# A change to a kernel

A Trainium2 kernel in raw Bass. Each change is traced through the code before it is run; then its result is given, and at the end why.

## The inputs

From the reference program:

~~~python
D_MODEL = 1024
BATCH = 1
SEQ = 512
DEPTH = 2
DEC_BATCH = 8
DEC_SEQ = 8
PAST_LEN = 2048
PAGE_SIZE = 128
N_EVEN = (DEPTH + 1) // 2
N_ODD = DEPTH // 2
ALPHA = (2 * DEPTH) ** 0.25
BETA = (8 * DEPTH) ** -0.25
LN_EPS = 1e-5
RMS_EPS = 1e-6
F32 = jnp.float32
A_WIDTH = D_MODEL // 2
POOL_WINDOWS = (2, 4, 8, 16)
A_GROUPS = len(POOL_WINDOWS)
A_GROUP_DIM = A_WIDTH // A_GROUPS
POOL_BUF = max(POOL_WINDOWS) - 1
B_WIDTH = D_MODEL // 2
B_HEADS = 4
B_HEAD_DIM = B_WIDTH // B_HEADS
CHUNK = 128
EVEN_IN = A_WIDTH + 2 * B_WIDTH
C_WIDTH = D_MODEL // 2
C_HEAD_DIM = 64
C_HEADS = C_WIDTH // C_HEAD_DIM
C_DECAY_LORA = 64
C_ICLR_LORA = 64
C_GATE_LORA = 128
C_COLS = 3 * C_WIDTH + C_DECAY_LORA + C_ICLR_LORA + C_GATE_LORA
RWKV_GN_EPS = 64e-5
D_HEADS = 8
D_NOPE = 64
D_ROPE = 32
D_VDIM = 64
Q_LORA = 256
KV_LORA = 128
D_WIDTH = D_HEADS * D_VDIM
D_COLS = Q_LORA + KV_LORA + D_ROPE
ODD_IN = C_COLS + D_COLS
MLA_SCALE = (D_NOPE + D_ROPE) ** -0.5
ROPE_BASE = 10000.0
~~~

The reference program's inputs, by name, type and shape:

~~~text
x_prompt: float32 [1, 512, 1024]
x_sample: float32 [8, 8, 1024]
state_pool_buf: float32 [1, 8, 15, 512]
state_rwkv: float32 [1, 8, 8, 64, 64]
state_shift: float32 [1, 8, 1, 1792]
cache_ckv: float32 [1, 160, 128, 128]
cache_kpe: float32 [1, 160, 128, 32]
page_table: int32 [8, 16]
ln_g: float32 [2, 2, 1024]
ln_b: float32 [2, 2, 1024]
w_in_even: float32 [1, 1024, 1536]
pool_w: float32 [1, 4, 128, 128]
pool_scale: float32 [1, 512]
sgu_ln_g: float32 [1, 512]
sgu_ln_b: float32 [1, 512]
sgu_w: float32 [1, 4, 128, 128]
sgu_b: float32 [1, 4, 128]
w_out_even: float32 [1, 1024, 1024]
w_in_odd: float32 [1, 1024, 2208]
rwkv_mu: float32 [1, 1792]
rwkv_w0: float32 [1, 512]
rwkv_w2: float32 [1, 64, 512]
rwkv_a0: float32 [1, 512]
rwkv_a2: float32 [1, 64, 512]
rwkv_g2: float32 [1, 128, 512]
rwkv_kk: float32 [1, 512]
rwkv_ka: float32 [1, 512]
rwkv_rk: float32 [1, 512]
rwkv_gn_g: float32 [1, 512]
rwkv_gn_b: float32 [1, 512]
mla_gq: float32 [1, 256]
mla_gkv: float32 [1, 128]
mla_wuq: float32 [1, 256, 768]
mla_wuk: float32 [1, 8, 128, 64]
mla_wuv: float32 [1, 8, 128, 64]
w_out_odd: float32 [1, 1024, 1024]
w_router: float32 [1024, 16]
router_bias: float32 [16]
w_gate: float32 [2, 16, 1024, 256]
w_up: float32 [2, 16, 1024, 256]
w_down: float32 [2, 16, 256, 1024]
~~~

## The kernel

This version passes the check below. Parts that the changes do not touch are left out, as marked.

~~~python
from contextlib import ExitStack
import numpy as np
import concourse.bass as bass
from concourse import mybir
ALU = mybir.AluOpType
ACT = mybir.ActivationFunctionType
AX = mybir.AxisListType
F32 = mybir.dt.float32
P = 128
D_MODEL = 1024
KC = D_MODEL // P
SEQ = 512
DEC_B, DEC_T = 8, 8
NS = DEC_B * DEC_T
T = SEQ + NS
ROWS = [P] * (SEQ // P) + [NS]
NT = len(ROWS)
# ... lines 18 to 30 left out
Q_LORA, KV_LORA, D_ROPE, D_NOPE = 256, 128, 32, 64
D_COLS = Q_LORA + KV_LORA + D_ROPE
NH = 8
HD = 64
MLA_SCALE = (D_NOPE + D_ROPE) ** -0.5
PAST = 2048
PAGE = 128
NPG = PAST // PAGE
N_EXP, EPG, NG = 16, 4, 4
# ... lines 40 to 46 left out
NSLOT = 5
def constant_table():
    cols = {}
    parts = []
    at = 0
    def put(name, a):
        nonlocal at
        full = np.zeros((P, a.shape[1]), np.float32)
        full[:a.shape[0]] = a
        cols[name] = (at, a.shape[1])
        at += a.shape[1]
        parts.append(full)
    i = np.arange(P)[:, None]
    t = np.arange(P)[None, :]
    chunk = i // CH == t // CH
    sub = i // SUB == t // SUB
    put("ident", np.eye(P))
    put("lane", i % D_ROPE * 1.0)
    put("cum", np.concatenate([chunk & (i <= t), chunk & (i < t)], 1))
    put("triu", i <= t)
# ... lines 67 to 72 stand in the diff
    sub = i // SUB == t // SUB
    put("ident64", i == t)
    put("mNd", sub & (i < t))
    put("mNo", ~sub & (i < t))
    put("mG2", i < t)
    put("mG3", -1.0 * (i <= t))
    put("mG4", i <= t)
    put("mMd", sub & (i > t))
    put("ofbatch", i // DEC_T == np.arange(DEC_B)[None, :])
    i = np.arange(NS)[:, None]
    t = np.arange(NS)[None, :]
    same = i // DEC_T == t // DEC_T
    put("sNd", same & (i < t))
    put("sG3", -1.0 * (same & (i <= t)))
    put("sG4", same & (i <= t))
    put("sMd", same & (i > t))
    put("scum", np.concatenate([same & (i <= t), same & (i < t)], 1))
    q = np.arange(NS)[:, None] % DEC_T
    b, k = np.arange(DEC_B)[None, :, None], np.arange(NS)[None, None, :]
    seen = (k // DEC_T == b) & (k % DEC_T <= q[:, :, None])
    put("negS", np.where(seen, 0.0, -BIG).reshape(NS, -1))
    corr = np.ones((P, HB, 16))
    for g, w in enumerate(WINDOWS):
        corr[:, g] = (w / np.minimum(w, np.arange(16) + 1.0))[None]
    put("corr", corr.reshape(P, -1))
    put("iota", np.tile(np.arange(N_EXP) - float(N_EXP), (P, 1)))
    put("headof", (np.arange(P)[:, None] // HD == np.arange(P)[None, :] // HD) * 1.0)
    put("headmean", (np.arange(P)[:, None] // HD == np.arange(P)[None, :] // HD) / HD)
    pos = np.concatenate([np.arange(SEQ), PAST + np.tile(np.arange(DEC_T), DEC_B)]).astype(np.float32)
    half = D_ROPE // 2
    inv = (np.float32(10000.0) ** (-np.arange(half, dtype=np.float32) / np.float32(half))).astype(np.float32)
    ang = (pos[:, None] * inv).astype(np.float32)
    cos, sin = np.cos(ang), np.sin(ang)
    pad = np.zeros((NT * P - T, half))
    put("cos", np.concatenate([cos, pad]).reshape(NT, P, half).transpose(1, 0, 2).reshape(P, -1))
    put("sin", np.concatenate([sin, pad]).reshape(NT, P, half).transpose(1, 0, 2).reshape(P, -1))
    rows = np.arange(P) % D_ROPE
    put("cosT", cos.T[rows % half])
    put("sinT", sin.T[rows % half] * np.where(rows < half, -1.0, 1.0)[:, None])
# ... lines 112 to 116 left out
def reserve(name, n=1):
    global N_JOBS
    JOBS[name] = (N_JOBS, n)
    N_JOBS += n
# ... lines 121 to 125 left out
    return [(name, tile, half) for name in names for half in range(2)]
def prompt_pieces(t):
    before = lambda *names: [(name, t - 1, 0) for name in names] if t > 0 else []
    return (halves(t, "MT", "M", "G2", "G3", "G4") + [("tokV", t, 0), ("tokA", t, 0)] + before("S0")
            + halves(t, "N2", "M2") + before("S1") + halves(t, "N4", "M4", "X1", "M8") + before("yS") + halves(t, "X2") + [("tokB", t, 0)] + halves(t, "X3") + before("mean") + [("tokK", t, 0)]
            + halves(t, "Y") + before("square") + [("HT", t, 0), ("H", t, 0), ("HT", t, 1), ("H", t, 1)]
            + halves(t, "G2V") + before("var") + halves(t, "H2T") + before("scale") + halves(t, "Z") + before("gate")
            + halves(t, "TT", "UW", "EQ", "F", "yUV"))
def sample_pieces(t):
    before = lambda *names: [(name, t - 1, 0) for name in names]
    return (halves(t, "MT", "M", "G2", "G3", "G4") + [("tokV", t, 0), ("tokA", t, 0)] + before("S0")
            + halves(t, "N2", "M2") + before("S1") + halves(t, "M4", "X1")
            + [("tokB", t, 0), ("tokK", t, 0)] + before("yS") + halves(t, "X2") + before("mean") + halves(t, "G2V")
            + before("square") + halves(t, "UW") + before("var") + [("WT", t, 0)] + before("scale") + [("EQ", t, 0)]
            + before("gate")
            + [("pT", t, 0), ("yUV", t, 0), ("pt", t, 0), ("mean", t, 0), ("select", t, 0), ("square", t, 0), ("up", t, 0),
               ("up", t, 1), ("var", t, 0), ("up", t, 2), ("up", t, 3), ("scale", t, 0), ("gate", t, 0)])
RECURRENCE = [piece for t in range(SAMPLE) for piece in prompt_pieces(t)] + sample_pieces(SAMPLE)
N_ATT = NH * (SEQ // P)
# ... lines 145 to 151 stand in the diff
PREPARE = ([("c", 0), ("rms", 0), ("c", 1), ("ranks", 0), ("rope", 0), ("c", 2), ("iclr", 0), ("iclr", 1), ("decay", 0),
            ("latents", 0), ("c", 3), ("iclr", 2), ("iclr", 3), ("decay", 1), ("decay", 2), ("dT", 0), ("dT", 1), ("dT", 2),
            ("c", 4), ("dT", 3), ("dT", 4), ("decay", 3), ("decay", 4), ("key", 0), ("c", 5), ("key", 1), ("c", 6),
            ("norm", 0), ("key", 2), ("c", 7), ("norm", 1), ("key", 3), ("c", 8), ("norm", 2), ("bon", 0), ("bon", 1),
            ("c", 9), ("norm", 3), ("cum", 0), ("bon", 2), ("c", 10), ("cum", 2), ("bon", 3), ("cum", 1),
            ("c", 11), ("bonus", 0), ("cum", 3), ("cum", 4), ("c", 12), ("bonus", 1), ("cum", 5), ("cum", 6),
            ("c", 13), ("bonus", 2), ("cum", 7), ("cum", 8), ("bonus", 3), ("cum", 9)])
CUM_ORDER = [at for name, at in PREPARE if name == "cum"]
for layer in range(LAYERS):
    L = f"{layer}."
    if layer % 2 == 0:
        reserve("v", NT)
        reserve("au", 10)
        reserve("mix", NT)
        for g in range(HB - 1):
            reserve(f"u{g + 1}", 2)
            reserve(f"pool{g}", 2)
        reserve(f"pool{HB - 1}", 2)
    else:
        for tile in range(NT):
            reserve(f"xT{tile}", 2)
            if tile > 0:
                reserve(f"dtok{tile - 1}")
        reserve(f"dtok{NT - 1}")
        for name, at in PREPARE:
            if name in PREPARE_JOBS:
                reserve(f"{name}{at}", PREPARE_JOBS[name])
        for name, tile, half in RECURRENCE:
            if name not in OFF_PE:
                reserve(f"{name}{tile}.{half}")
        reserve("qpe", 8)
        reserve("q0a", 2)
        reserve("q0b", 2)
        for u in range(N_ATT + LAG + 2):
            if u < N_ATT:
                reserve(f"S{u}")
                if u % 4 in (1, 2) and u + 4 < N_ATT:
                    reserve(f"q{u // 4 + 1}{'ab'[u % 4 - 1]}", 2)
            if 0 <= u - LAG < N_ATT:
                reserve(f"PT{u - LAG}")
            if 0 <= u - LAG - 1 < N_ATT:
                reserve(f"O{u - LAG - 1}")
            if u - LAG - 2 >= 0 and (u - LAG - 2) % 4 == 3:
                reserve(f"yd{(u - LAG - 2) // 4}")
        reserve("own")
        for b in range(DEC_B + 1):
            if b < DEC_B:
                reserve(f"Sb{b}l", 3)
            if b > 0:
                reserve(f"PTb{b - 1}", 3)
            if b < DEC_B:
                reserve(f"Sb{b}h")
            if b > 0:
# ... lines 205 to 211 stand in the diff
    first, n = JOBS[name]
    assert 0 <= i < n, (name, i)
    return first + i
SPARSE = ["T0", "T1", "GU", "HT", "D0", "D1"]
SPARSE_ORDER = {}
for kind in ("T0", "T1"):
    SPARSE_ORDER[0, kind] = len(SPARSE_ORDER)
for e in range(N_EXP + 1):
    for at, kind in ((e + 1, "T0"), (e + 1, "T1"), (e - 1, "HT"), (e, "GU"), (e - 1, "D0"), (e - 1, "D1")):
        if 0 <= at < N_EXP:
            SPARSE_ORDER[at, kind] = len(SPARSE_ORDER)
def sparse_job(layer, e, kind):
    return job(f"{layer}.e0") + SPARSE_ORDER[e, kind]
def batch_job(b, g):
    return job(f"Sb{b}l", g) if g < 3 else job(f"Sb{b}h", g - 3)
def rec(name, tile, half=0):
    return job(f"{name}{tile}.{half}")
NSPARSE = NSLOT + 6
NXG = 4
# ... lines 231 to 243 left out
for layer in range(LAYERS):
# ... lines 245 to 263 left out
    at, out = 0, {}
# ... lines 265 to 276 left out
        at, n = spec[name]
        out[:a.shape[0], at:at + n] = np.asarray(a).reshape(a.shape[0], n)
    return out
def lay_out(i):
# ... lines 281 to 286 left out
    for r, n in enumerate(LOADED):
        kind, *rest = BLOCKS[n][0]
        if kind in ("ein", "oin") and rest[0] >= (4 if kind == "ein" else 7):
            first, q = (4, rest[0] - 4) if kind == "ein" else (7, rest[0] - 7)
            w = chunks(f("w_in_even" if kind == "ein" else "w_in_odd")[0][:, 256 * first:])[:, 4 * q:4 * q + 4]
            stream[r].reshape(P, 4, 512)[:, :, 0:w.shape[2]] = w
        elif kind in ("ein", "oin"):
            w = chunks(f("w_in_even" if kind == "ein" else "w_in_odd")[0][:, 256 * rest[0]:256 * rest[0] + 256])
            stream[r].reshape(P, KC, 256)[:, :, 0:w.shape[2]] = w
        elif kind == "wout":
# ... lines 297 to 299 left out
        elif kind == "w_gu":
            both = [chunks(f(k)[rest[0], rest[1]])[:, 4 * rest[2]:4 * rest[2] + 4] for k in ("w_gate", "w_up")]
            stream[r] = np.concatenate(both, 2).reshape(P, SLOT)
        else:
            stream[r] = chunks(f(kind)[rest[0], rest[1]]).reshape(P, SLOT)
# ... lines 305 to 362 left out
def program(nc, A, outs):
    ctx = ExitStack()
    with ctx:
        def sb(name, cols, rows=P):
            return ctx.enter_context(nc.sbuf_tensor(name, [rows, cols], F32))
        def sem(name):
            return ctx.enter_context(nc.semaphore(name))
# ... lines 370 to 380 left out
        work = sb("work", WORK)
        def view(t, at, *shape):
            n = int(np.prod(shape))
            v = t[:, at:at + n]
            names = "abcd"[:len(shape)]
            if len(shape) > 1:
                v = v.rearrange(f"p ({' '.join(names)}) -> p {' '.join(names)}", **dict(zip(names, shape)))
            return v
# ... lines 389 to 392 left out
        def c(name, rows=P):
            at, n = CCOL[name]
            return const[0:rows, at:at + n]
# ... lines 396 to 414 left out
        cleared = sem("cleared")
        dve_step = sem("dve_step")
        act_step = sem("act_step")
        ln_var = sem("ln_var")
        ln_std = sem("ln_std")
        ln_affine = sem("ln_affine")
        ln_scaled = sem("ln_scaled")
        ln_done = sem("ln_done")
        stored = sem("stored")
        pooled_ready = sem("pooled_ready")
        vn_var = sem("vn_var")
        vn_std = sem("vn_std")
        vn_ready = sem("vn_ready")
        gated = sem("gated")
        gates_ready = sem("gates_ready")
        sel_ready = sem("sel_ready")
        counted = sem("counted")
        logits_ready = sem("logits_ready")
        scores_ready = sem("scores_ready")
# ... lines 434 to 439 stand in the diff
        silu_done = [sem(f"silu_done{k}") for k in range(LAYERS)]
        y_stored = [[sem(f"y_stored{k}{i}") for i in range(NYS)] for k in range(LAYERS)]
        combined = [sem(f"combined{k}") for k in range(LAYERS)]
        gathered = [[sem(f"gathered{k}{i}") for i in range(NT)] for k in range(LAYERS)]
        rwkv_loaded = sem("rwkv_loaded")
        state_loaded = sem("state_loaded")
        table_loaded = sem("table_loaded")
        kpe_rows = sem("kpe_rows")
        mla_loaded = sem("mla_loaded")
        page_loaded = [sem(f"page_loaded{i}") for i in range(NPGB)]
        gathered_pages = [sem(f"gathered_pages{i}") for i in range(NPGB)]
        state_stored = sem("state_stored")
        pc_begun = sem("pc_begun")
        xs_ready = sem("xs_ready")
        ranks_ready = sem("ranks_ready")
        rms_sum = sem("rms_sum")
        rms_std = sem("rms_std")
        mla_rows = sem("mla_rows")
        ld_ready = sem("ld_ready")
# ... lines 459 to 475 left out
        def bank(n, *shape):
            b = banks[n % NBANK]
            if not shape:
                return b[:, :]
            m = int(np.prod(shape))
            names = "abcd"[:len(shape)]
            v = b[:, 0:m]
            if len(shape) > 1:
                v = v.rearrange(f"p ({' '.join(names)}) -> p {' '.join(names)}", **dict(zip(names, shape)))
            return v
        def claim(pe, n):
            if n >= NBANK:
                pe.wait_ge(emptied[n % NBANK], n // NBANK)
        def done(ins, n):
            ins.then_inc(filled[n % NBANK], 1)
        def take(eng, n):
            eng.wait_ge(filled[n % NBANK], n // NBANK + 1)
        def give(ins, n):
            ins.then_inc(emptied[n % NBANK], 1)
        def landed(eng, first, count):
            for n in range(max(first, first + count - NBANK), first + count):
                eng.wait_ge(emptied[n % NBANK], n // NBANK + 1)
        def landed_all(eng, name):
            landed(eng, *JOBS[name])
        def ejob(layer, e, kind):
            return sparse_job(layer, e, kind)
# ... lines 502 to 566 left out
        score, biased, t0, t1, sel, gates, logit, both = g_
# ... lines 568 to 571 left out
        o += 3 * NT * NG
        s1 = view(work, o, NT)
        s2 = view(work, o + NT, NT)
        row = view(work, o + 2 * NT, NT, 2)
        gate2 = view(work, o + 4 * NT, NT, 2)
        total = view(work, o + 6 * NT, N_EXP)
        o += 6 * NT + N_EXP
        assert o <= 5600, o
        o = 5600
        yg = view(work, o, NT, 2, D_MODEL)
        xg = view(work, o, NXG, D_MODEL)
        o += NXG * D_MODEL
        xgT = view(work, o, 2, KC, P)
        o += 2 * D_MODEL
        yS = view(work, o, NYS, D_MODEL)
        o += NYS * D_MODEL
        hgS = view(work, o, D_EXP)
        hS = view(work, o + D_EXP, 2, D_EXP)
        hTS = view(work, o + 3 * D_EXP, 2, 2, P)
# ... lines 591 to 596 stand in the diff
        xrows = nc.dram_tensor("xrows", [(N_EXP - 1) * P + P * NT, D_MODEL], F32).ap()
        yrows = nc.dram_tensor("yrows", [N_EXP * P, D_MODEL], F32).ap()
        o = 0
        rw_at = o
        o += RW_W
        stateS = view(work, o, 4, DEC_B, HD)
        o += 4 * DEC_B * HD
        assert o <= 2 * NPG * P + 512 + NH * NS, o
        o = 2 * NPG * P + 512 + NH * NS
        cqT = view(work, o, 2, T)
        o += 2 * T
        ckvT = view(work, o, T)
        o += T
        kpeT = view(work, o, T)
        o += T
        ckv = view(work, o, NT, KV_LORA)
        o += NT * KV_LORA
        xs_at = o
        xs = view(work, o, CT, T)
# ... lines 616 to 642 left out
        def rw(name, *shape, rows=slice(0, P)):
            return view(work, rw_at + RW[name][0], *shape)[rows]
# ... lines 645 to 736 left out
        def _(sp):
            def load(n, last_job):
                if last_job is not None:
                    take(sp, last_job)
                if BLOCKS[n][0][0] != "scratch":
                    sp.dma_start(slot(n, SLOT), A["stream"][ROW_AT[n]]).then_inc(slot_loaded[n % NSLOT], 16)
            def load_spare(layer, j):
                sp.dma_start(sparse_slot(layer, j, SLOT), A["stream"][ROW_AT[FIRST_EXPERT_BLOCK[layer] + j]])\
                    .then_inc(spare_loaded[layer][j % NSPARSE], 16)
            n = 0
            while n < len(BLOCKS):
                key = BLOCKS[n][0]
                if n == 4:
                    sp.dma_start(const[:, :], A["const"]).then_inc(const_loaded, 16)
                if n == 5:
                    sp.dma_start(x_t[:, :], A["x"]).then_inc(x_loaded, 16)
                if key[0] == "wout" and key[1:] == (1, 0):
                    sp.wait_ge(table_loaded, 32)
                    landed(sp, rec("gate", SAMPLE) - NBANK + 1, NBANK)
                    for b in range(DEC_B):
                        ids = page_ids(sp, b, range(0, SP_PAGES))
                        pages_free(sp, b)
                        load_pages(sp, b, ids, page_loaded)
                if key[0] in ("w_gu", "w_down") and n - NSLOT >= FIRST_EXPERT_BLOCK[key[1]]:
                    layer = key[1]
                    rest = range(n, FIRST_EXPERT_BLOCK[layer] + 3 * N_EXP)
                    take(sp, job(f"{layer}.p{NT - 1}"))
                    for j in (NSLOT, NSLOT + 1):
                        load_spare(layer, j)
                    flag = is_crowded(sp, layer)
                    with sp.If(flag > 0):
                        for m in rest:
                            load(m, BLOCKS[m - NSLOT][1])
                    with sp.Else():
                        sp.wait_ge(scattered[layer], 32 * NT)
                        for j in range(NSLOT + 2, 3 * N_EXP):
                            if j >= NSPARSE:
                                take(sp, ejob(layer, (j - NSPARSE) // 3, "D1" if (j - NSPARSE) % 3 == 2 else "GU"))
                            load_spare(layer, j)
                    n = rest.stop
                    continue
                load(n, BLOCKS[n - NSLOT][1] if n >= NSLOT else None)
                n += 1
        @block.gpsimd
        def _(pool):
            def ln_params(k):
                pool.dma_start(lnp[:, :], A["ln"][k].partition_broadcast(P)).then_inc(ln_loaded, 16)
            def pool_mixture(layer):
                pool.wait_ge(rows_cleared, 16)
                pool.wait_ge(early_rows, layer + 1)
                for tile in range(NT):
                    if tile == BATCHES[1][0]:
                        pool.wait_ge(rows_ready, layer + 1)
                    r = ROWS[tile]
                    for k in range(2):
                        pool.indirect_dma_start(
                            out=xrows, out_offset=bass.IndirectOffsetOnAxis(ap=rowi[0:r, 2 * tile + k:2 * tile + k + 1], axis=0),
                            in_=x[0:r, tile, :], in_offset=None).then_inc(scattered[layer], 16)
# ... lines 795 to 892 left out
        def _(pe):
# ... lines 894 to 903 left out
            def mixture(layer):
                L = f"{layer}."
                def half_output(half, tile):
                    w = [weights(pe, ("wout", layer, 2 * half + q)) for q in range(2)]
                    n = job(f"{L}{'op'[half]}{tile}")
                    claim(pe, n)
                    for k in range(KC):
                        i = pe.matmul(bank(n)[0:ROWS[tile], :], cat[:, k, tok(tile)],
                                      slot(w[k // 4], 4, 512)[:, k % 4, :], start=(k == 0), stop=(k == KC - 1))
                    done(i, n)
                def router_logits(tile):
                    n = job(f"{L}rt{tile}")
                    if tile == 0:
                        pe.wait_ge(router_loaded, 32)
                    landed(pe, job(f"{L}mT{tile}"), 2)
                    claim(pe, n)
                    for k in range(KC):
                        i = pe.matmul(bank(n)[0:ROWS[tile], 0:N_EXP], xT[:, k, tok(tile)], wr[:, k, :],
                                      start=(k == 0), stop=(k == KC - 1))
                    done(i, n)
                def rows_before(batch):
                    n = job(f"{L}pos{batch}")
                    pos = bank(n, 3, N_EXP)
                    pe.wait_ge(counted, 2 * layer + batch + 1)
                    claim(pe, n)
                    at = work[:, both_at + N_EXP * 3 * batch:both_at + N_EXP * 3 * batch + 3 * N_EXP]
# ... lines 930 to 935 stand in the diff
                    elif kind == "p":
                        half_output(1, at)
                    elif kind == "mT":
# ... lines 939 to 944 stand in the diff
                with pe.If(flag > 0):
                    every_expert(layer)
                with pe.Else():
# ... lines 948 to 954 stand in the diff
                        for k in range(4):
                            i = pe.transpose(bank(n, 4, P)[:, k, :], xg[:, e % NXG, P * (4 * g + k):P * (4 * g + k + 1)], ident)
                        done(i, n)
                def hidden(e):
                    for q in range(2):
                        sparse_weights(pe, layer, 3 * e + q)
                    landed(pe, ejob(layer, e, "T0"), 2)
                    n = ejob(layer, e, "GU")
                    claim(pe, n)
                    for k in range(KC):
                        i = pe.matmul(bank(n), xgT[:, e % 2, k, :],
                                      sparse_slot(layer, 3 * e + k // 4, 4, 512)[:, k % 4, :],
                                      start=(k == 0), stop=(k == KC - 1))
                    done(i, n)
                def turn_hidden(e):
                    landed(pe, ejob(layer, e, "GU"), 1)
                    n = ejob(layer, e, "HT")
                    claim(pe, n)
                    for k in range(2):
# ... lines 974 to 996 left out
            def every_expert(layer):
                L = f"{layer}."
                for j in (NSLOT, NSLOT + 1):
                    pe.wait_ge(spare_loaded[layer][j], 16)
                for e in range(N_EXP):
                    w = [weights(pe, ("w_gu", layer, e, q)) for q in range(2)]
                    for m in range(2):
                        for s, (a, nn) in enumerate(SPLITS):
                            for u in range(2):
                                n = job(f"{L}e{e}", 4 * m + 2 * s + u)
# ... lines 1007 to 1013 left out
                    landed(pe, job(f"{L}e{e}"), 8)
                    for half in range(2):
                        for tile in range(NT):
                            n = job(f"{L}e{e}", 8 + NT * half + tile)
# ... lines 1018 to 1145 left out
            def recurrence(name, tile, half):
# ... lines 1147 to 1152 left out
                rows = [slice(HD * s, HD * s + HD) for s in range(2)]
# ... lines 1154 to 1167 left out
                if name in products:
# ... lines 1169 to 1171 left out
                    for j in range(4):
                        for s, k in (crossed if prompt else [(0, 0), (1, 0)]):
                            i = pe.matmul(bank(n + s, 4, HD)[chunks[k], j, :], a[rows[s], j, at(k)], b[rows[s], j, at(k)],
# ... lines 1175 to 1216 left out
                elif name == "EQ":
                    landed(pe, rec("UW", tile, 0), 2)
                    landed(pe, rec("G3", tile, 0), 2)
                    if prompt:
# ... lines 1221 to 1223 left out
                        for j in range(4):
                            for k, s in crossed:
                                i = pe.matmul(bank(n + k, 4, 2, HD)[rows[s], j], d["W"][chunks[k], s, j, :],
# ... lines 1227 to 1229 left out
                    else:
                        claim(pe, n)
                        for j in range(4):
                            for s in range(2):
                                i = pe.matmul(bank(n, 4, HD)[rows[s], j], d["W"][0:r, s, j, :], d["G3"][0:r, s, j, :],
                                              start=True, stop=True)
                        done(i, n)
                elif name in ("F", "yUV"):
# ... lines 1238 to 1248 left out
                    for j in range(4):
                        for at_, (a, b) in enumerate(terms):
                            for k, s in crossed:
                                rc = chunks[k]
                                i = pe.matmul(bank(n + k, 4, HD)[rows[s], j], d[a][rc, s, j, :], d[b][rc, s, j, :],
# ... lines 1254 to 1256 left out
                elif name in ("S0", "S1"):
# ... lines 1258 to 1266 left out
                    for j in range(4):
                        for p0 in rows:
# ... lines 1269 to 1271 left out
                elif name == "yS":
# ... lines 1273 to 1275 left out
                    for j in range(4):
                        for k in range(2):
                            for p0 in rows:
# ... lines 1279 to 1296 left out
                elif name == "WT":
                    claim(pe, n)
                    for j in range(4):
                        for s, p0 in enumerate(rows):
# ... lines 1301 to 1303 left out
                elif name == "pT":
# ... lines 1305 to 1308 left out
                    for j in range(4):
                        for b in range(DEC_B):
                            for p0 in rows:
# ... lines 1312 to 1320 left out
                elif name == "up":
# ... lines 1322 to 1325 left out
                    for s, p0 in enumerate(rows):
# ... lines 1327 to 1332 left out
            def latent_attention():
# ... lines 1334 to 1423 left out
                def batch_values(b):
                    landed_all(pe, f"PTb{b}")
# ... lines 1426 to 1462 left out
        def _(act):
# ... lines 1464 to 1467 left out
            def copy_xT(name, tile):
                for g in range(2):
                    n = job(name, g)
                    take(act, n)
                    give(act.copy(xT[:, 4 * g:4 * g + 4, tok(tile)], bank(n, 4, P)[:, :, 0:ROWS[tile]]), n)
            def norm(k, tile):
                i, r = NT * k + tile, ROWS[tile]
                act.wait_ge(ln_var, i + 1)
                act.activation(rstd[0:r, tile:tile + 1], rstd[0:r, tile:tile + 1], ACT.Sqrt).then_inc(ln_std, 1)
                act.wait_ge(ln_affine, i + 1)
                act.activation(x[0:r, tile, :], acc[0:r, tile, :], ACT.Identity, bias=nmr[0:r, tile:tile + 1],
                               scale=rstd[0:r, tile:tile + 1]).then_inc(ln_scaled, 1)
            def router_scores(layer, batch):
                a, b = BATCHES[batch]
                act.wait_ge(logits_ready, 2 * layer + batch + 1)
                act.activation(score[:, a:b, :], logit[:, a:b, :], ACT.Sigmoid).then_inc(scores_ready, 1)
            def mixture(layer):
                L = f"{layer}."
                for tile in range(NT):
                    norm(2 * layer, tile)
                    if tile == 3:
# ... lines 1489 to 1494 stand in the diff
                        for m in range(2):
                            for s, (a, nn) in enumerate(SPLITS):
                                n = job(f"{L}e{e}", 4 * m + 2 * s)
                                take(act, n)
                                give(act.activation(hg[:, e % 2, m, a:a + nn], bank(n)[:, 0:nn], ACT.Silu), n)
                with act.Else():
# ... lines 1501 to 1507 stand in the diff
                            n = ejob(layer, e + 1, "T0")
                            take(act, n)
                            give(act.copy(xgT[:, (e + 1) % 2, 0:4, :], bank(n, 4, P)), n)
                        if e > 0:
                            n = ejob(layer, e - 1, "HT")
                            take(act, n)
                            give(act.copy(hTS[:, (e - 1) % 2, :, :], bank(n, 2, P)), n)
                        if 0 <= e < N_EXP:
                            n = ejob(layer, e, "GU")
                            take(act, n)
                            if e > 0:
                                landed(act, ejob(layer, e - 1, "GU"), 1)
                            act.activation(hgS, bank(n)[:, 0:D_EXP], ACT.Silu).then_inc(silu_done[layer], 1)
                            if e + NXG < N_EXP:
                                take(act, ejob(layer, e, "T1"))
                                load_rows(e + NXG)
                        if e > 0:
                            n = ejob(layer, e - 1, "D0")
                            if e - 1 >= NYS:
                                act.wait_ge(y_stored[layer][(e - 1) % NYS], 16 * ((e - 1) // NYS))
                            take(act, n)
                            give(act.copy(yS[:, (e - 1) % NYS, 0:512], bank(n)), n)
# ... lines 1530 to 1552 left out
            def latent_rows(tile):
# ... lines 1554 to 1556 left out
                give(act.copy(pd[0:r, tile, :], bank(n)[0:r, 0:D_COLS]), n)
# ... lines 1558 to 1572 left out
            def prepare(name, at):
                n = job(f"{name}{at}") if name in PREPARE_JOBS else None
                if name == "c":
                    act.wait_ge(pc_begun, max(at + 1, 2))
                    take(act, n)
                    give(act.copy(pc[:, at % 2, 1:1 + T // 2], bank(n)[:, 0:T // 2]), n)
                    take(act, n + 1)
                    act.copy(pc[:, at % 2, 1 + T // 2:1 + SEQ], bank(n + 1)[:, 0:SEQ - T // 2])
                    sample = bank(n + 1)[:, SEQ - T // 2:T // 2].rearrange("p (b t) -> p b t", b=DEC_B)
                    give(act.copy(pc[:, at % 2, 1 + SEQ:].rearrange("p (b t) -> p b t", b=DEC_B)[:, :, 1:], sample), n + 1)
# ... lines 1583 to 1600 left out
                elif name == "dT":
                    r = ROWS[at]
                    take(act, n)
                    act.copy(cqT[:, :, tok(at)], bank(n, 4, P)[:, 0:2, 0:r])
                    act.copy(ckvT[:, tok(at)], bank(n, 4, P)[:, 2, 0:r])
                    give(act.copy(kpeT[:, tok(at)], bank(n, 4, P)[:, 3, 0:r]), n)
# ... lines 1607 to 1619 left out
            def recurrence(name, tile, half):
# ... lines 1621 to 1624 left out
                if name in ("N2", "M2", "N4", "M4", "M8", "Y", "HT", "H", "H2T", "G2V"):
                    take(act, n)
                    give(act.copy(d["GV" if name == "G2V" else name][0:r, half], bank(n, 4, HD)[0:r]), n)
                elif name in ("tokA", "tokV", "tokB", "tokK"):
                    take(act, n)
                    if not prompt and name in ("tokV", "tokK"):
                        if name == "tokV":
                            act.copy(by_pair(d["V"][0:r]), bank(n, 4, 2, HD)[0:r])
                        give(act.copy(by_pair((pv if name == "tokV" else BK)[NS:P]), bank(n, 4, 2, HD)[NS:P]), n)
# ... lines 1634 to 1637 left out
                elif name == "UW":
                    take(act, n)
                    act.copy(d["W"][0:r, half], bank(n, 4, 2, HD)[0:r, :, 0])
                    give(act.copy(d["U"][0:r, half], bank(n, 4, 2, HD)[0:r, :, 1]), n)
                elif name == "F":
                    take(act, n)
                    give(act.copy(F[:, :, half], bank(n, 4, HD)), n)
                elif name == "WT":
                    take(act, n)
                    give(act.copy(WQ[:, :, 0, :], bank(n, 4, NS)), n)
                elif name == "pT":
                    take(act, n)
                    for k in range(2):
                        i = act.copy(pq[:, k].rearrange("p j (b t) -> p j b t", b=DEC_B),
                                     bank(n, 4, DEC_B, 2, DEC_T)[:, :, :, k, :])
                    give(i, n)
                elif name == "yUV" and prompt:
                    take(act, n)
                    give(act.copy(by_chunk(y_sb)[:, :, half], bank(n, 4, CH)), n)
# ... lines 1657 to 1662 left out
            def latent_attention():
                def latent_query(h, part):
                    for s, (a, nn) in enumerate(SPLITS):
                        n = job(f"q{h}{part}", s)
                        take(act, n)
                        if part == "a":
                            give(act.copy(qnT[0:D_NOPE, a:a + nn], bank(n)[0:D_NOPE, 0:nn]), n)
                        elif s == 0:
                            give(act.copy(qlat[:, h % 2, 0:nn], bank(n)[:, 0:nn]), n)
                        else:
                            give(act.copy(qlatS[:, :, h, :], bank(n, DEC_B, DEC_T)), n)
# ... lines 1674 to 1683 left out
                for u in range(N_ATT + LAG + 2):
# ... lines 1685 to 1688 left out
                    if 0 <= u - LAG < N_ATT:
# ... lines 1690 to 1694 left out
                        give(act.copy(pPT[:, v % 2, 0:v % 4 + 1, :], bank(n, 4, P)[:, 0:v % 4 + 1, :]), n)
                    if 0 <= u - LAG - 1 < N_ATT:
# ... lines 1697 to 1701 left out
                        give(act.copy(oT[:, v // 4 % 2, v % 4, :], bank(n)[:, 0:P]), n)
                for b in range(DEC_B + 1):
                    for g in range(3 if b > 0 else 0):
                        n = job(f"PTb{b - 1}", g)
                        take(act, n)
                        if g < 2:
                            give(act.copy(pTs[:, (b - 1) % 2, 8 * g:8 * g + 8, :], bank(n, 8, NS)), n)
                        else:
                            give(act.copy(pTs[0:NS, (b - 1) % 2, NPG, :], bank(n)[0:NS, 0:NS]), n)
# ... lines 1711 to 1719 left out
                    if b > 0:
                        n = job(f"Ob{b - 1}")
                        take(act, n)
                        give(act.copy(oTs[:, :, b - 1, :], bank(n, NH, DEC_T)), n)
# ... lines 1724 to 1729 left out
        def _(dve):
# ... lines 1731 to 1764 left out
            def first_of(out, key, top, a, b, width):
                nt = b - a
                step(dve.tensor_reduce(top, key, AX.X, ALU.max))
                step(dve.tensor_tensor(out, key, top.unsqueeze(2).broadcast_to([P, nt, width]), ALU.is_equal))
# ... lines 1769 to 1771 left out
                step(dve.tensor_tensor(out, iota, top.unsqueeze(2).broadcast_to([P, nt, width]), ALU.is_equal))
            def copy_logits(layer, tile):
                r = ROWS[tile]
                n = job(f"{layer}.rt{tile}")
                take(dve, n)
                give(dve.tensor_copy(logit[0:r, tile, :], bank(n)[0:r, 0:N_EXP]), n)
                if tile + 1 in (b for _, b in BATCHES):
# ... lines 1779 to 1781 left out
            def route(layer, batch):
                a, b = BATCHES[batch]
# ... lines 1784 to 1787 left out
                dve.wait_ge(scores_ready, 2 * layer + batch + 1)
                if batch == 0:
# ... lines 1790 to 1792 left out
                hi = of(t0)[:, :, 0:2 * NG]
# ... lines 1794 to 1803 left out
                step(dve.tensor_tensor(v4(t0), v4(biased), wide(of(gt)), ALU.min))
                first_of(of(sel), of(t0), s1[:, a:b], a, b, N_EXP)
                step(dve.scalar_tensor_tensor(of(t0), of(sel), -2 * BIG, of(t0), ALU.mult, ALU.add))
                first_of(of(t1), of(t0), s1[:, a:b], a, b, N_EXP)
                dve.tensor_tensor(of(both), of(sel), of(t1), ALU.add).then_inc(sel_ready, 1)
                dve.wait_ge(sel_ready, 2 * layer + batch + 1)
                if batch == 0:
                    dve.tensor_copy(earlier[:, 1, :], both[:, 0, :])
                    dve.tensor_tensor(earlier[:, 2, :], both[:, 0, :], both[:, 1, :], ALU.add).then_inc(counted, 1)
                else:
                    dve.tensor_tensor(earlier[:, 1, :], earlier[:, 0, :], both[:, 3, :], ALU.add)
                    dve.tensor_tensor(earlier[NS:P, 2, :], earlier[NS:P, 0, :], both[NS:P, 3, :], ALU.add)
                    step(dve.tensor_tensor(earlier[0:NS, 2, :], earlier[0:NS, 0, :], both[0:NS, 3, :], ALU.add))
                    dve.tensor_tensor(earlier[0:NS, 2, :], earlier[0:NS, 2, :], both[0:NS, 4, :], ALU.add).then_inc(counted, 1)
                step(dve.tensor_tensor(of(gates), of(both), of(score), ALU.mult))
                step(dve.tensor_reduce(s2[:, a:b], of(gates), AX.X, ALU.add))
                step(dve.reciprocal(s2[:, a:b], s2[:, a:b]))
                step(dve.tensor_tensor(of(gates), of(gates), s2[:, a:b].unsqueeze(2).broadcast_to([P, nt, N_EXP]), ALU.mult))
            def assign(layer, batch):
                a, b = BATCHES[batch]
                nt = b - a
                of = lambda v: v[:, a:b]
                n = job(f"{layer}.pos{batch}")
                take(dve, n)
                pos = bank(n, 3, N_EXP)
                base = c("rowbase")
                if batch == 0:
                    give(dve.tensor_tensor(of(t0), pos, base.unsqueeze(1).broadcast_to([P, nt, N_EXP]), ALU.add), n)
                else:
                    dve.tensor_tensor(t0[:, 3], pos[:, 0], base, ALU.add)
# ... lines 1834 to 1839 stand in the diff
                    dve.tensor_reduce(row[:, a:b, k], of(biased), AX.X, ALU.add)
                    step(dve.tensor_reduce(gate2[:, a:b, k], of(one), AX.X, ALU.add))
                i = dve.tensor_copy(rowi[:, 2 * a:2 * b], row[:, a:b].rearrange("p t k -> p (t k)"))
                if batch == 0:
                    i.then_inc(early_rows, 1)
                    step(dve.tensor_tensor(earlier[:, 0, :], earlier[:, 2, :], both[:, 2, :], ALU.add))
                else:
                    step(dve.tensor_scalar(s1[:, 0:1], s1[:, 0:1], float(P), None, ALU.is_gt))
                    dve.tensor_copy(crowded[0:1, 0:1], s1[0:1, 0:1]).then_inc(rows_ready, 1)
            def mixture(layer):
                L = f"{layer}."
                dve.memset(nobody, 0.0)
                dve.memset(earlier[:, 0, :], 0.0)
                step(dve.memset(logit[:, NT - 1, :], 0.0))
                norm_output(layer, 0)
                norm_output(layer, 1)
                copy_logits(layer, 0)
                norm_output(layer, 2)
                copy_logits(layer, 1)
                norm_output(layer, 3)
                copy_logits(layer, 2)
                route(layer, 0)
                norm_output(layer, 4)
                copy_logits(layer, 3)
                assign(layer, 0)
# ... lines 1865 to 1870 stand in the diff
                step(i)
                flag = is_crowded(dve, layer)
                steps_before = step.count[0]
                with dve.If(flag > 0):
                    for e in range(N_EXP):
                        for m in range(2):
                            for s, (a, nn) in enumerate(SPLITS):
                                n = job(f"{L}e{e}", 4 * m + 2 * s)
                                landed(dve, n, 1)
                                take(dve, n + 1)
                                give(dve.tensor_tensor(hT[:, e % 2, m, a:a + nn], hg[:, e % 2, m, a:a + nn],
                                                       bank(n + 1)[:, 0:nn], ALU.mult), n + 1)
                        for half in range(2):
                            for tile in range(NT):
                                r = ROWS[tile]
                                n = job(f"{L}e{e}", 8 + NT * half + tile)
                                take(dve, n)
                                cols = slice(512 * half, 512 * half + 512)
                                give(dve.scalar_tensor_tensor(acc[0:r, tile, cols], bank(n)[0:r, :], gates[0:r, tile, e:e + 1],
                                                              acc[0:r, tile, cols], ALU.mult, ALU.add), n)
                    landed_all(dve, f"{L}e{N_EXP - 1}")
# ... lines 1892 to 2025 left out
            landed_all(dve, "mix")
# ... lines 2027 to 2157 left out
            def recurrence(name, tile, half):
# ... lines 2159 to 2168 left out
                elif name in ("M", "G2", "G3", "G4"):
                    take(dve, n)
                    kind = {"M": "Md", "G2": "G2" if prompt else "Nd"}.get(name, name)
                    give(dve.tensor_tensor(d["Md" if name == "M" else name][0:r, half], src, mask(kind), ALU.mult), n)
# ... lines 2173 to 2241 left out
            def latent_attention():
# ... lines 2243 to 2299 left out
                for b in range(DEC_B + 1):
                    if b > 0:
                        v = b - 1
                        landed(dve, batch_job(v, 3), 1)
                        if v >= 1:
                            landed_all(dve, f"PTb{v - 1}")
# ... lines 2306 to 2324 left out
def kernel(**inputs):
# ... lines 2326 to 2329 left out
    for name, a in lay_out(inputs).items():
        a = np.ascontiguousarray(a)
        arrays[f"in_{name}_dram"] = a
        args[name] = nc.dram_tensor(f"in_{name}_dram", a.shape, mybir.dt.from_np(a.dtype), kind="ExternalInput").ap()
    for name, shape in OUTS.items():
        outs[name] = nc.dram_tensor(f"out_{name}_dram", shape, F32, kind="ExternalOutput").ap()
# ... lines 2336 to 2338 left out
~~~

## The check

Each version is built for the chip and then run in the instruction-level simulator with its race detector on. The run must end, and the outputs must be finite and agree with the reference within bounds. A version can fail by a data race, a semaphore race, a deadlock, NaN or inf, wrong values, a read of memory that it has not written, or a refusal by the build. The simulator fills memory that was never written with NaN and refuses most reads of bytes that still belong to an earlier tile.

## Change 1, to the kernel above

~~~diff
--- before.py
+++ after.py
@@ -67,6 +67,7 @@
     put("negtri", np.where(t <= i, 0.0, -BIG))
     put("before", i < t)
     put("ones", np.ones((P, P)))
+    put("slots", np.tile(np.arange(P) * 1.0, (P, 1)))
     put("rowbase", np.tile(P * np.arange(N_EXP) * 1.0, (P, 1)))
     i = np.arange(P)[:, None] % CH
     t = np.arange(CH)[None, :]
@@ -145,7 +146,7 @@
 LAG = 2
 FRONT = [("o", 0), ("p", 0), ("o", 1), ("mT", 0), ("p", 1), ("rt", 0), ("o", 2), ("mT", 1), ("p", 2), ("rt", 1),
          ("o", 3), ("mT", 2), ("p", 3), ("rt", 2), ("o", 4), ("mT", 3), ("p", 4), ("rt", 3), ("pos", 0),
-         ("mT", 4), ("rt", 4), ("pos", 1)]
+         ("rows", 0), ("mT", 4), ("rt", 4), ("pos", 1), ("rows", 1)]
 BATCHES = [(0, 3), (3, NT)]
 C_ORDER = [12, 13, 4, 5, 6, 7, 0, 1, 2, 3, 8, 9, 10, 11]
 PREPARE_JOBS = {"c": 2, "decay": 1, "iclr": 2, "norm": 2, "dT": 1, "bonus": 2, "cum": 1}
@@ -205,7 +206,8 @@
                 reserve(f"Ob{b - 1}")
         reserve("ydS")
     for kind, tile in FRONT:
-        reserve(f"{L}{kind}{tile}", 2 if kind == "mT" else 1)
+        if (kind, tile) != ("rows", 1):
+            reserve(f"{L}{kind}{tile}", 2 if kind in ("mT", "rows") else 1)
     for e in range(N_EXP):
         reserve(f"{L}e{e}", 8 + 2 * NT)
 def job(name, i=0):
@@ -434,6 +436,7 @@
         early_rows = sem("early_rows")
         rows_ready = sem("rows_ready")
         rows_cleared = sem("rows_cleared")
+        first_slots = sem("first_slots")
         scattered = [sem(f"scattered{k}") for k in range(LAYERS)]
         xg_loaded = [[sem(f"xg_loaded{k}{i}") for i in range(NXG)] for k in range(LAYERS)]
         spare_loaded = [[sem(f"spare_loaded{k}{i}") for i in range(NSPARSE)] for k in range(LAYERS)]
@@ -591,6 +594,7 @@
         o += 5 * D_EXP
         assert o <= WORK, o
         spare = [t[:, SLOT * i:SLOT * i + SLOT] for t in (cat_t, xT_t, work) for i in range(2)]
+        of_first = view(work, 0, NT, P)
         zero = work[:, WORK - D_MODEL - 16:WORK - 16]
         rowi = ctx.enter_context(nc.sbuf_tensor("rowi", [P, NT * 2], mybir.dt.int32))
         crowded = ctx.enter_context(nc.sbuf_tensor("crowded", [1, 1], mybir.dt.int32))
@@ -930,6 +934,18 @@
                     pe.matmul(pos, c("before"), at.rearrange("p (t e) -> p t e", e=N_EXP), start=True, stop=False)
                     i = pe.matmul(pos, c("ones"), earlier, start=False, stop=True)
                     done(i, n)
+                def first_rows(batch):
+                    n = job(f"{L}rows0")
+                    pe.wait_ge(first_slots, 2 * layer + batch + 1)
+                    for half in range(2):
+                        if batch == 0:
+                            claim(pe, n + half)
+                        for tile in range(*BATCHES[batch]):
+                            i = pe.matmul(bank(n + half), of_first[0:ROWS[tile], tile, :],
+                                          x[0:ROWS[tile], tile, 512 * half:512 * half + 512],
+                                          start=(tile == 0), stop=(tile == NT - 1))
+                        if batch == 1:
+                            done(i, n + half)
                 for kind, at in FRONT:
                     if kind == "o":
                         half_output(0, at)
@@ -939,6 +955,8 @@
                         turn_x(f"{L}mT{at}", 2 * layer, at)
                     elif kind == "rt":
                         router_logits(at)
+                    elif kind == "rows":
+                        first_rows(at)
                     else:
                         rows_before(at)
                 flag = is_crowded(pe, layer)
@@ -948,7 +966,10 @@
                     own_tokens(layer)
             def own_tokens(layer):
                 def turn_rows(e):
-                    pe.wait_ge(xg_loaded[layer][e % NXG], 16 * (e // NXG + 1))
+                    if e == 0:
+                        landed(pe, job(f"{layer}.rows0"), 2)
+                    else:
+                        pe.wait_ge(xg_loaded[layer][e % NXG], 16 * (e // NXG + (e % NXG > 0)))
                     for g in range(2):
                         n = ejob(layer, e, f"T{g}")
                         claim(pe, n)
@@ -1489,6 +1510,9 @@
                         router_scores(layer, 0)
                     copy_xT(f"{L}mT{tile}", tile)
                 router_scores(layer, 1)
+                n = job(f"{L}rows0")
+                take(act, n)
+                give(act.copy(xg[:, 0, 0:512], bank(n)), n)
                 flag = is_crowded(act, layer)
                 with act.If(flag > 0):
                     for e in range(N_EXP):
@@ -1501,7 +1525,7 @@
                     def load_rows(e):
                         act.dma_start(xg[:, e % NXG, :], xrows[P * e:P * e + P, :]).then_inc(xg_loaded[layer][e % NXG], 16)
                     act.wait_ge(scattered[layer], 32 * NT)
-                    for e in range(NXG):
+                    for e in range(1, NXG):
                         load_rows(e)
                     for e in range(-1, N_EXP + 1):
                         if e + 1 < N_EXP:
@@ -1834,6 +1858,11 @@
                     dve.tensor_tensor(t0[0:NS, 4], pos[0:NS, 1], base[0:NS], ALU.add)
                     give(dve.tensor_reduce(s1[:, 0:1], pos[:, 2], AX.X, ALU.max), n)
                 landed(dve, n, 1)
+                for tile in range(a, b):
+                    r = ROWS[tile]
+                    i = dve.tensor_scalar(of_first[0:r, tile, :], c("slots", r), t0[0:r, tile, 0:1],
+                                          both[0:r, tile, 0:1], ALU.is_equal, ALU.mult)
+                i.then_inc(first_slots, 1)
                 for k, one in enumerate((sel, t1)):
                     dve.tensor_tensor(of(biased), of(one), of(t0), ALU.mult)
                     step(dve.tensor_tensor(of(one), of(one), of(gates), ALU.mult))
@@ -1865,6 +1894,9 @@
                 copy_logits(layer, 4)
                 route(layer, 1)
                 assign(layer, 1)
+                n = job(f"{L}rows0") + 1
+                take(dve, n)
+                give(dve.tensor_copy(xg[:, 0, 512:], bank(n)), n)
                 for tile in range(NT):
                     r = ROWS[tile]
                     i = dve.tensor_scalar(acc[0:r, tile, :], x[0:r, tile, :], ALPHA, None, ALU.mult)
~~~

### Trace

1. The hunks in order.
   - `put("slots", ...)`: the constant table gains 128 columns, 0..127 in every row.
   - `FRONT`: adds ("rows",0) after ("pos",0), and ("rows",1) last.
   - `reserve`: only `rows0` is reserved, with two jobs. Later job numbers move by 2 per layer.
   - A new semaphore `first_slots`.
   - `of_first = view(work, 0, NT, P)`: `work` columns 0..639.
   - PE `first_rows(batch)`: waits `first_slots`, reads `of_first` and `x`, accumulates into two banks.
   - The `FRONT` dispatch gains "rows".
   - `turn_rows`: e == 0 waits for the `rows0` banks to be emptied; the other experts use a new threshold.
   - ACT copies bank `rows0` to `xg[:, 0, 0:512]`.
   - `load_rows` starts at 1.
   - DVE `assign` writes `of_first` and increments `first_slots`.
   - DVE copies bank `rows0`+1 to `xg[:, 0, 512:]`.

2. Values. For expert 0, `rowbase` is 0, and `t0[..., 0]` is the count of earlier rows that chose expert 0. `tensor_scalar(... ALU.is_equal, ALU.mult)` gives (slot == t0) * both, a one-hot row for a chosen token and zeros otherwise. PE then forms `of_first.T @ x`, which is 128 slots by 512 columns. Unfilled slots come out as zero. Rows r..127 of tile 4 are never written, and `of_first[0:ROWS[tile], ...]` does not read them. The values are right.

3. Is `t0` complete when it is read as a pointer scalar? A [P,1] scalar produced by the preceding op can be stale without a wait. `landed(dve, n, 1)` stands between: in batch 0 the `give` is on the `t0` write itself; in batch 1 it is on the later `tensor_reduce` of the same in-order engine, and the last `t0` write has that reduce behind it. `both` is covered by `dve.wait_ge(sel_ready, ...)`. The operands are fp32 in SBUF, and the two scalars share a dtype, which the engine requires. Legal.

4. `first_slots` counts. Each `assign` increments once: layer 0 gives 1, 2; layer 1 gives 3, 4. PE waits for `2 * layer + batch + 1` = 1, 2, 3, 4. The increment sits on the last `tensor_scalar` of the batch. Earlier tiles' writes precede it on the strict FIFO, the pattern used for `counted` as well. The counts match.

5. PSUM accumulation. Call `rows0` = n. Batch 0 claims n and n+1 and issues tiles 0, 1, 2 with `start` only at tile 0. Batch 1 issues tiles 3, 4 with `stop` at 4, then `done`. In between come `mT4` (n+2, n+3), `rt4` (n+4), `pos1` (n+5). `NBANK` is in an omitted line. The skill's PSUM page gives 8 banks; with eight, those jobs use six distinct banks, so no `first_mm` clears an open group. `e0` begins at n+6, and its job at n+8 must claim the bank after `give`. Closed for 8 banks.

6. Deadlock? PE order: `pos0`, `rows0`, `mT4`, `rt4`, `pos1`, `rows1`. `rows0` waits for DVE `assign(layer, 0)`, which follows `copy_logits(layer, 3)` and needs `rt3` and `pos0`, both issued earlier. `norm_output(layer, 4)` needs o4 and p4, also earlier. `rows1` waits for `assign(layer, 1)`, which takes `pos1`, issued just before. ACT takes `rows0` after `router_scores(layer, 1)`, and nothing PE needs for `rows1` stands behind it. DVE takes n+1 after `assign(layer, 1)`. No cycle.

7. `xg` semaphores. Slot 1, e=1: 16*(0+1)=16. Slot 0, e=4: 16*(1+0)=16, its first load. e=8: 32. e=5 in slot 1: 32. e=12: 48, e=15: 64. `load_rows(4)` follows `take(act, ejob(layer, 0, "T1"))`, and T1 of e=0 followed `landed(pe, job(rows0), 2)`, so both copies and both readers of slot 0 precede the DMA. Correct.

8. Who else uses `work` columns 0..639 during the front? `spare = [t[:, SLOT * i:SLOT * i + SLOT] for t in (cat_t, xT_t, work) for i in range(2)]`, and a slot is viewed as 4 x 512, so SLOT = 2048. With `NSPARSE = NSLOT + 6` = 11, spare indices 5..10 are cat 0, cat 1, xT 0, xT 1, work 0, work 1. The body of `sparse_slot` is omitted, but loading 5 and 6 right after `take(sp, job p4)` fits cat, whose last reader is `p4`. Index 9 is then `work[:, 0:2048]`, which covers all of `of_first`.

9. When does SP write index 9? In its Else: `sp.wait_ge(scattered[layer], 32 * NT)`, then j = 7, 8, 9, 10 with no `take`, because `if j >= NSPARSE` starts at 11. `scattered` comes from Pool's scatters, whose waits are `early_rows` and `rows_ready`, both incremented by DVE in `assign`.

10. Does any of that include PE's reads in `first_rows(1)`? In `assign(layer, 1)` DVE increments `first_slots`, goes on with the `k` loop, and increments `rows_ready`. It waits for no PE instruction after `first_slots`. The first wait on PE's batch 1 matmuls is `take(dve, n)` for `rows0`+1, after `assign` returns, and `take(act, n)` on ACT. Neither leads to `rows_ready`, `scattered` or SP. `p4`, taken by SP, precedes `rows1`. So PE's read of `of_first[:, 3..4, :]` (columns 384..639) and SP's DMA into `work[:, 0:2048]` have only a common ancestor, DVE.

11. Could batch 0's reads be covered? Yes: PE matmuls complete in order, `pos1` follows them, and DVE takes `pos1` before `rows_ready`. DVE's own writes to `of_first` also precede `rows_ready`. Only batch 1's reads are open. A scatter takes microseconds, so the matmuls usually finish first, but that is timing and no semaphore states it.

12. Does `xT` (7, 8) share the flaw? Its last front reader is `rt4`; DVE takes that bank in `copy_logits(layer, 4)` before `rows_ready`. Ordered. The new read is the only one that outlives the `rows_ready` signal.

13. Remaining places. The router views lie in omitted lines; ending below 5600 leaves room above the spares' 4096, so overlap with `of_first` is not shown. SBUF growth is 512 bytes per partition; the total cannot be formed. The dense branch's `hg`/`hT` placement is omitted.

14. Forecast: arithmetic, counts and banks hold. The fault is the unordered pair of PE reading `of_first` in batch 1 and SP's load of spare index 9 over the same bytes, present in each layer that takes the sparse branch. The race detector should report it. The residual doubt is the omitted bodies of `sparse_slot` and `is_crowded`.

Verdict before the run: it fails with a data race (chance of passing: 13 in 100).

### Result

The version failed with a data race.

~~~text
RaceCondition: Single-core race (core 0)
WRITE(work) without proper synchronization with prior op READ(work) which is PE instruction #369, but this WRITE is only synchronized with PE instructions through #366. The current op is SDMA packets on HWDGE queue of SP (qSPDynamicHW) engines 0,1,2,3,4,5,6,7,8,9,10,11,12,13,14,15 (#21 on engine 0).
Prior Instruction I-3268 :  PE Matmult out=[dt.float32@bank2_set:[[512, 128], [1, 512]]] in=[dt.float32@x_set+3584:[[5120, 128], [1, 512]], dt.float32@work_set+384:[[16450, 128], [1, 128]]] start_tensor_calc=False stop_tensor_calc=False tile_size=(128, 128) tile_position=(0, 0) 
Current Instruction I-184 :  SP DMACopy out=[dt.float32@work_set:[[16450, 128], [1, 2048]]] in=[dt.float32@in_stream_dram_set+4980736:[[2048, 128], [1, 2048]]] queue=qSPDynamicHW mode=Copy oob_is_err=True cce_op=AluOpType.bypass single_packet=False ant_dge_precooked=True  update:S[spare_loaded09]+=16
~~~

## Trying a fix

Step 10 found it: PE #369 (I-3268) reads `work` from column 384, tile 3 of `of_first`, while SP's I-184, updating `spare_loaded09`, is ordered only through #366. SP must wait for `rows0`'s second bank to be filled, which delays no DVE or Pool signal.

~~~diff
--- before.py
+++ after.py
@@ -774,4 +774,5 @@
                     with sp.Else():
                         sp.wait_ge(scattered[layer], 32 * NT)
+                        take(sp, job(f"{layer}.rows0", 1))
                         for j in range(NSLOT + 2, 3 * N_EXP):
                             if j >= NSPARSE:
~~~

The second bank's `done` sits on the last matmul of `first_rows(1)`, so PE's in-order completion covers every `of_first` read before spares 7 to 10 load. PE needs nothing from those loads to get there, so no cycle arises, and no count or space changes. The remaining risk is a hidden fault: another race in layer 1, or an overlap in the dense branch, whose `hg` and `hT` placement is left out. Chance of passing: 85 in 100.

The patched version passed the check.

The run confirms that waiting for the second `rows0` bank removes the reported race and that no other fault shows in this check; the patched version was not run on a chip. The patch cures the fault. It also holds the loads of spares 7 and 8, which need no such wait: by the mapping of step 8, which rests on the left-out body of `sparse_slot`, they lie in `xT`, whose last front reader is already covered. The placement of `hg` and `hT` stays open.

## Why change 1 failed

The rule comes from the Trainium skill's architecture page: engines run in parallel and are ordered only through semaphores. Before the change, the signals that release the spare loads were enough. SP took `p4`, the last front reader of `cat`, and DVE took the last reader of `xT` before it raised `rows_ready`.

A chip could be harmed as well, since the load may replace the one-hot rows during the read. The scatters' latency likely makes that rare; this was not run on a chip.

The trace in hindsight. The forecast before the change's run was right, and step 10 decided it. Steps 8 and 9 supplied the address and the missing `take`. Step 9 is incomplete on one point: Pool also waits at `pool.wait_ge(rows_cleared, 16)`, whose increment stands in left-out lines. The message shows that this wait does not order the load after the batch 1 reads.

Step 8 inferred the mapping of spare index 9 without the body of `sparse_slot`; the message bears it out. The result also settles that the sparse branch is taken in layer 0, since the write updates `spare_loaded09`. Step 11's split between batches fits the message as well. Step 5 took `NBANK` as 8 from the size of PSUM; that line stays unprinted. Step 13 left the router views and the dense branch open. The patched version raised no report, but layer 0 does not run the dense branch on these inputs, so the pass does not test that branch in layer 0.

To carry over. When a new operand is placed in memory that a later DMA reuses, trace the signals that release that DMA and check that one of them follows the last read of the operand, not just its last write.
